# A change to a kernel

A Trainium2 kernel in Tile. Each change is traced through the code before it is run; then its result is given, and at the end why.

## The inputs

From the reference program:

~~~python
D_MODEL = 1024
BATCH = 1
SEQ = 256
DEPTH = 2
HEAD_DIM = 64
A_HEADS = 4
IDX_HEADS = 8
IDX_DIM = 64
DSA_TOPK_MAX = 256
DSA_IDX_SCALE = (IDX_HEADS ** -0.5) * (IDX_DIM ** -0.5)
B_HEADS = 4
MOBA_BLOCK = 256
MOBA_TOPK = 3
MOBA_Q_CHUNK = 64
C_HEADS = 8
Q_BLOCK = 128
D_FF = 2816
ROPE_THETA = 10000.0
RMS_EPS = 1e-6
A_WIDTH = A_HEADS * HEAD_DIM
B_WIDTH = B_HEADS * HEAD_DIM
C_WIDTH = C_HEADS * HEAD_DIM
MIX_WIDTH = A_WIDTH + B_WIDTH + C_WIDTH
IN_SIZES = (A_WIDTH, HEAD_DIM, HEAD_DIM, IDX_HEADS * IDX_DIM, IDX_DIM, IDX_HEADS,
            B_WIDTH, B_WIDTH, B_WIDTH,
            C_WIDTH, C_WIDTH, C_WIDTH, C_HEADS, C_WIDTH)
IN_WIDTH = sum(IN_SIZES)
kernel_name = "hybrid_dsa_moba_fox_macaron"
_drawn_inputs = setup_inputs
def setup_inputs(seed: int = 0) -> dict:
    key = jax.random.key(seed)
    ks = jax.random.split(key, 24)
    def w(k, shape, fan_in):
        return jax.random.normal(k, shape, jnp.float32) * (fan_in ** -0.5)
    def gain(k, shape):
        return 1.0 + 0.05 * jax.random.normal(k, shape, jnp.float32)
    return {
        "x": jax.random.normal(ks[0], (BATCH, SEQ, D_MODEL), jnp.float32),
        "ffn1_norm": gain(ks[1], (DEPTH, D_MODEL)),
        "ffn1_w_gate": w(ks[2], (DEPTH, D_MODEL, D_FF), D_MODEL),
        "ffn1_w_up": w(ks[3], (DEPTH, D_MODEL, D_FF), D_MODEL),
        "ffn1_w_down": w(ks[4], (DEPTH, D_FF, D_MODEL), D_FF),
        "mix_norm": gain(ks[5], (DEPTH, D_MODEL)),
        "w_in": w(ks[6], (DEPTH, D_MODEL, IN_WIDTH), D_MODEL),
        "forget_bias": jax.random.uniform(ks[7], (DEPTH, C_HEADS), jnp.float32, 1.0, 4.0),
        "a_q_norm": gain(ks[8], (DEPTH, HEAD_DIM)),
        "a_k_norm": gain(ks[9], (DEPTH, HEAD_DIM)),
        "b_q_norm": gain(ks[10], (DEPTH, HEAD_DIM)),
        "b_k_norm": gain(ks[11], (DEPTH, HEAD_DIM)),
        "c_q_norm": gain(ks[12], (DEPTH, HEAD_DIM)),
        "c_k_norm": gain(ks[13], (DEPTH, HEAD_DIM)),
        "w_out": w(ks[14], (DEPTH, MIX_WIDTH, D_MODEL), MIX_WIDTH),
        "ffn2_norm": gain(ks[15], (DEPTH, D_MODEL)),
        "ffn2_w_gate": w(ks[16], (DEPTH, D_MODEL, D_FF), D_MODEL),
        "ffn2_w_up": w(ks[17], (DEPTH, D_MODEL, D_FF), D_MODEL),
        "ffn2_w_down": w(ks[18], (DEPTH, D_FF, D_MODEL), D_FF),
    }
def setup_inputs(seed=0):
    import zlib
    import numpy as np
    out = dict(_drawn_inputs(seed))
    spreads = {}
    factors = {'a_q_norm': 6.051,
     'a_k_norm': 5.381,
     'b_q_norm': 6.539,
     'b_k_norm': 7.018,
     'c_q_norm': 6.051,
     'c_k_norm': 5.632}
    for name, (base, spread) in spreads.items():
        noise = np.random.default_rng([zlib.crc32(name.encode()), seed]).standard_normal(out[name].shape)
        drawn = base * np.exp(spread * noise) if base else spread * noise
        out[name] = __import__('jax').numpy.asarray(drawn.astype(out[name].dtype))
    for name, factor in factors.items():
        out[name] = (out[name] * factor).astype(out[name].dtype)
    return out
~~~

## The kernel

This version passes the check below. Parts that the changes do not touch are left out, as marked.

~~~python
import itertools
from contextlib import ExitStack
import numpy as np
import concourse.bass as bass
import concourse.tile as tile
from concourse import mybir
from concourse._compat import with_exitstack
F32 = mybir.dt.float32
F32R = mybir.dt.float32r
I32 = mybir.dt.int32
AF = mybir.ActivationFunctionType
ALU = mybir.AluOpType
AX = mybir.AxisListType
PSUM = bass.MemoryType.PSUM
P = 128
S = 256
D = 1024
KT = D // P
DFF = 2816
NF = DFF // P
DEPTH = 2
HD = 64
TOPK = 64
EPS = 1e-6
NEG = -1e30
IDX_SCALE = (8 ** -0.5) * (64 ** -0.5)
RSQRT_MAGIC = 1597463007.0 - (1 << 22) - (1 << 30)
RAW_BUFS = 5
SPLIT_BUFS = 8
HID_BUFS = 6
DOWN_LAG = 4
WARM = 6
BRIDGE = 3
P_BUFS = 4
EARLY = "Q S q m0 e0 m1 e1 m2 e2 b0 b1 m3 B0 B1 e3 j"
AC_ORDER = """
# ... lines 37 to 42 left out
B_TURN, A_ROPE, B_STEP, A_ROOT, A_TURN, SUMS_STEP, TOP_STEP, A_STEP = 18, 18, 20, 21.3, 28.5, 21, 15, 30
CHUNKS = [
# ... lines 45 to 53 left out
OUT_ORDER = [2, 3, 0, 1, 4, 5, 6, 7]
class Weights:
    def __init__(self, tc, raw_pool, split_pool):
        self.nc = tc.nc
        self.raw_pool, self.split_pool = raw_pool, split_pool
        self.raws, self.units = [], []
        self.raw_tiles, self.split_tiles, self.srcs = {}, {}, {}
        self.left = []
        self.by_hand = 0
        self.n_dma = self.n_raw_done = self.n_split = self.n_low = self.n_used = 0
    def add_raw(self, shape, parts):
        self.raws.append((shape, parts))
        self.left.append(0)
        return len(self.raws) - 1
    def add_unit(self, raw, view, n, shape):
        self.units.append((raw, view, n, shape))
        self.left[raw] += 1
    def issue(self):
        while self.n_dma < len(self.raws) and self.n_dma < self.n_raw_done + RAW_BUFS:
            shape, parts = self.raws[self.n_dma]
            n = shape[0] * shape[1]
            t = self.raw_pool.tile([P, 2048], F32, name="raw", tag="raw")
            self.raw_tiles[self.n_dma] = t[:, :n].rearrange("p (a b) -> p a b", a=shape[0])
            if self.n_dma >= self.by_hand:
                for i in range(len(parts)):
                    self.load(self.n_dma, i)
            self.n_dma += 1
    def load(self, raw, i):
        at, src = self.raws[raw][1][i]
        self.nc.sync.dma_start(self.raw_tiles[raw][at], src)
    def pump(self, count=1, low=None):
        for _ in range(count):
            if self.n_split - self.n_used >= SPLIT_BUFS - 1:
                return
            if self.n_split < len(self.units):
                self.high()
            if self.n_low < self.n_split - (self.n_split < len(self.units)):
                self.low(low)
    def high_tiles(self):
        raw, view, n, shape = self.units[self.n_split]
        src = view(self.raw_tiles[raw])
        h = self.split_pool.tile([P, 1024], F32R, name="wh", tag="wh")
        l = self.split_pool.tile([P, 1024], F32R, name="wl", tag="wl")
        hv = h[:, :n].rearrange("p (a b) -> p a b", a=shape)
        lv = l[:, :n].rearrange("p (a b) -> p a b", a=shape)
        self.split_tiles[self.n_split] = (hv, lv)
        self.srcs[self.n_split] = src
        self.n_split += 1
        return src, hv, lv
    def high(self):
        src, hv, _ = self.high_tiles()
        self.nc.scalar.copy(hv, src)
    def low(self, engine=None):
        hv, lv = self.split_tiles[self.n_low]
        (engine or self.nc.vector).tensor_tensor(lv, self.srcs[self.n_low], hv.bitcast(F32), op=ALU.subtract)
        self.low_done()
    def low_done(self):
        del self.srcs[self.n_low]
        raw = self.units[self.n_low][0]
        self.n_low += 1
        self.left[raw] -= 1
        if self.left[raw] == 0:
            self.n_raw_done += 1
            self.issue()
    def unit(self, i):
        assert self.n_low > i
        return self.split_tiles[i]
    def take(self):
        while self.n_low <= self.n_used:
            self.low()
        r = self.split_tiles.pop(self.n_used)
        self.n_used += 1
        return r
@with_exitstack
def kernel_body(ctx: ExitStack, tc: tile.TileContext, x, ffn1_norm, ffn1_w_gate, ffn1_w_up, ffn1_w_down,
# ... lines 129 to 131 left out
    cp = ctx.enter_context(tc.tile_pool(name="cp", bufs=1))
    raw_pool = ctx.enter_context(tc.tile_pool(name="raw", bufs=RAW_BUFS))
    split_pool = ctx.enter_context(tc.tile_pool(name="split", bufs=SPLIT_BUFS))
    xp = ctx.enter_context(tc.tile_pool(name="xp", bufs=1))
    hp = ctx.enter_context(tc.tile_pool(name="hp", bufs=HID_BUFS))
    tp = ctx.enter_context(tc.tile_pool(name="tp", bufs=9))
    sm = ctx.enter_context(tc.tile_pool(name="sm", bufs=4))
    at = ctx.enter_context(tc.tile_pool(name="at", bufs=1))
    pp = ctx.enter_context(tc.tile_pool(name="pp", bufs=4))
    psum = ctx.enter_context(tc.tile_pool(name="psum", bufs=4, space=PSUM))
    dp = ctx.enter_context(tc.tile_pool(name="dp", bufs=1, space=bass.MemoryType.DRAM))
    ctx.enter_context(tc.manual_schedule())
    V, A, G, T = nc.vector, nc.scalar, nc.gpsimd, nc.tensor
    def bank(tag):
        return psum.tile([P, 512], F32, name="ps_" + tag, tag=tag)
    def turn(ps, i, src):
        for e, b in enumerate(ps):
            r = slice(64 * e, 64 * e + 64)
            T.transpose(b[:, 64 * i:64 * i + 64], src[r], ident[r, r])
    def turned(ps, dst, copies):
        for e, copy in enumerate(copies):
            d = dst[..., 64 * e:64 * e + 64]
            n = 64
            for k in d.shape[1:-1]:
                n *= k
            src = ps[e][:, :n]
            if len(d.shape) == 3:
                src = src.rearrange("p (b j) -> p b j", j=64)
            else:
                src = src.rearrange("p (a b j) -> p a b j", a=d.shape[1], j=64)
            copy(d, src)
    def by_block(ap):
        return ap.rearrange("p h (t c) -> p (h t) c", c=P)
    def tmp(n):
        return tp.tile([P, 512], F32, name="tmp", tag="tmp")[:, :n]
    trunk = xp.tile([P, 2, D], F32, name="trunk")
    cst = cp.tile([P, 384], F32, name="cst")
    ident = cp.tile([P, P], F32, name="ident")
    rows, more_rows = tmp(P)[:16], tmp(P)[:32]
    gT = cp.tile([P, 48], F32, name="gT")
    def load_gains(to, g, eng):
        eng.dma_start(to, g.rearrange("l (k p) -> (l k) p", p=P))
    def turn_gains():
        ps = bank("gu")
        T.transpose(ps[:, :16], rows, ident[:16, :16])
        V.tensor_copy(gT[:, 0:16], ps[:, :16])
    ones = cp.tile([P, P], F32, name="ones")
    G.memset(ones, 1.0)
    minus_half = cp.tile([P, 32], F32, name="minus_half")
    G.memset(minus_half, -0.5)
    G.affine_select(out=ident, in_=ones, pattern=[[-1, P]], compare_op=ALU.is_equal, fill=0.0, base=0,
                    channel_multiplier=1)
    def load_x(mp):
        cols = slice(256 * mp, 256 * mp + 256)
        nc.sync.dma_start(trunk[:, :, cols], x[0].rearrange("(t p) d -> p t d", p=P)[:, :, cols])
    load_x(0)
    load_gains(rows, ffn1_norm, nc.scalar)
    A.activation(tmp(P), ones, AF.Exp)
    def head_gains(l):
        gb = at.tile([P, 4, HD], F32, name="gb", tag="sg")
        for i, g in enumerate((a_q_norm, a_k_norm, b_q_norm, b_k_norm)):
            nc.sync.dma_start(gb[:, i], bass.AP(tensor=g.tensor, offset=g.offset + l * HD, ap=[[0, P], [1, HD]]))
        return gb
    W = Weights(tc, raw_pool, split_pool)
    def add_ffn(wg, wu, wd, first=False):
        gsrc, usrc, dsrc = (w.rearrange("(k p) c -> p k c", p=P) for w in (wg, wu, wd))
        rid = {}
        def half(kind, i):
            j = i // 2
            if (kind, j) not in rid:
                if kind == "d":
                    rid[kind, j] = W.add_raw((2, D), [(np.s_[:], dsrc[:, 2 * j:2 * j + 2, :])])
                else:
                    src = gsrc if kind == "g" else usrc
                    src = src[:, :, 256 * j:256 * j + 256]
                    cuts = [np.s_[:]]
                    if first and j < 2:
                        cuts = ([np.s_[:, 0:2], np.s_[:, 2:4], np.s_[:, 4:8]],
                                [np.s_[:, :, 0:P], np.s_[:, :, P:2 * P]])[j]
                    rid[kind, j] = W.add_raw((KT, 256), [(c, src[c]) for c in cuts])
            o = i % 2
            if kind == "d":
                W.add_unit(rid[kind, j], lambda r, o=o: r[:, o:o + 1, :], D, 1)
            elif first and j == 0:
                W.add_unit(rid[kind, j], lambda r, o=o: r[:, 4 * o:4 * o + 4], D, 4)
            else:
                W.add_unit(rid[kind, j], lambda r, o=o: r[:, :, o * P:(o + 1) * P], D, KT)
        for f in range(NF):
            half("g", f)
            half("u", f)
            if f == NF - 1:
                half("d", f - 1 - DOWN_LAG)
            if DOWN_LAG <= f != NF - 2:
                half("d", f - DOWN_LAG)
        for k in range(NF - DOWN_LAG, NF):
            half("d", k)
    def add_mixer(wi, wo):
        isrc = wi.rearrange("(k p) c -> p k c", p=P)
        osrc = wo.rearrange("(k p) c -> p k c", p=P)
        for _, cols in CHUNKS:
            n = sum(c[1] for c in cols)
            for hf in range(2):
                r = W.add_raw((4, n), [(np.s_[:, :, o:o + w], isrc[:, 4 * hf:4 * hf + 4, c:c + w])
                                       for c, w, o in cols])
                for i in range(2):
                    W.add_unit(r, lambda r, i=i: r[:, 2 * i:2 * i + 2, :], 2 * n, 2)
        for j in range(0, 8, 2):
            k0 = OUT_ORDER[j]
            r = W.add_raw((2, D), [(np.s_[:], osrc[:, k0:k0 + 2, :])])
            for i in range(2):
                W.add_unit(r, lambda r, i=i: r[:, i:i + 1, :], D, 1)
    for l in range(DEPTH):
        add_ffn(ffn1_w_gate[l], ffn1_w_up[l], ffn1_w_down[l], l == 0)
        add_mixer(w_in[l], w_out[l])
        add_ffn(ffn2_w_gate[l], ffn2_w_up[l], ffn2_w_down[l])
    W.by_hand = 4
# ... lines 248 to 264 left out
    W.issue()
    fb = cp.tile([P, DEPTH, 8], F32, name="fb")
    gc = cp.tile([P, 2, DEPTH], F32, name="gc")
    def load_small():
        nc.sync.dma_start(cst, const)
        nc.sync.dma_start(fb, bass.AP(tensor=forget_bias.tensor, offset=forget_bias.offset,
                                      ap=[[0, P], [8, DEPTH], [1, 8]]))
        for i, g in enumerate((c_q_norm, c_k_norm)):
            for e in range(2):
                nc.sync.dma_start(gc[HD * e:HD * (e + 1), i], g.rearrange("l d -> d l"))
    future = cst[:, 0:P]
    cs = cst[:, P:3 * P].rearrange("p (t c) -> p t c", t=2)
    causal = cp.tile([P, 3 * P], F32, name="causal")
    cqa = [at.tile([P, 8, HD], F32, name=f"cqa{t}", tag=f"cqa{t}") for t in range(2)]
    cka = [at.tile([P, 8, HD], F32, name=f"cka{t}", tag=f"cka{t}") for t in range(2)]
    va = [at.tile([P, 8, HD], F32, name=f"va{t}", tag=f"va{t}") for t in range(2)]
    lf = at.tile([P, 2, 8], F32, name="lf", tag="lf")
    sums_of = dp.tile([8, S], F32, name="sums_of")
    vA = [at.tile([P, HD], F32, name=f"vA{t}", tag=f"vA{t}") for t in range(2)]
    vB = [at.tile([P, 4, HD], F32, name=f"vB{t}", tag=f"vB{t}") for t in range(2)]
    def mm(o, l, r, start, stop):
        T.matmul(o, l, r, start=start, stop=stop, skip_group_check=True)
    def mm3(o, lhs, rhs, start, stop):
        mm(o, lhs[0], rhs[0], start, False)
        mm(o, lhs[0], rhs[1], False, False)
        mm(o, lhs[1], rhs[0], False, stop)
    def rsqrt(dst, src, per, n, tag):
        y = sm.tile([P, 32], F32, name="y_" + tag, tag="y_" + tag, bufs=1)[:, :n]
        V.tensor_scalar(dst, src, per, EPS, op0=ALU.mult, op1=ALU.add)
        G.tensor_tensor(y, dst, minus_half[:, :n], op=ALU.pow)
        return y
    class Norm:
        def __init__(self, which, l):
            self.col = 16 * which + 8 * l
            self.x = xp.tile([P, KT, 2, S], F32R, name="xhl", tag="xhl")
            self.h, self.l = self.x[:, :, 0], self.x[:, :, 1]
            self.ss = sm.tile([P, 4], F32, name="ss4", tag="ss4")
        def high(self, m, src):
            A.activation(self.h[:, m], src, AF.Copy, scale=gT[:, self.col + m:self.col + m + 1])
        def low(self, m, src):
            V.scalar_tensor_tensor(self.l[:, m], src, gT[:, self.col + m:self.col + m + 1],
                                   self.h[:, m].bitcast(F32), op0=ALU.mult, op1=ALU.subtract)
        def turn(self, mp):
            ps = bank("acc").rearrange("p (m s) -> p m s", m=2)
            for t in range(2):
                for i in range(2):
                    T.transpose(ps[:, i, t * P:(t + 1) * P], trunk[:, t, (2 * mp + i) * P:(2 * mp + i + 1) * P], ident)
            return ps
        def half(self, c):
            ps = [self.turn(2 * c + i) for i in range(2)]
            srcs = [(4 * c + i, ps[i // 2][:, i % 2]) for i in range(4)]
            for m, src in srcs:
                self.high(m, src)
            for m, src in srcs:
                self.low(m, src)
            for t in range(2):
                self.squares(t, c)
        def squares(self, t, c):
            A.activation(tmp(512), trunk[:, t, 512 * c:512 * c + 512], AF.Square,
                         accum_out=self.ss[:, 2 * c + t:2 * c + t + 1])
        def sums(self):
            a = sm.tile([P, 2], F32, name="msq", tag="msq")
            V.tensor_tensor(a, self.ss[:, 0:2], self.ss[:, 2:4], op=ALU.add)
            self.r = rsqrt(a, a, 1.0 / D, 2, "n")
        def broadcast(self, more=False):
            ps = bank("acc")
            for t in range(2):
                T.transpose(ps[:, t * P:(t + 1) * P], self.r[:, t:t + 1].to_broadcast([P, P]), ident)
            if more:
                T.transpose(ps[:, S:S + 32], more_rows, ident[:32, :32])
            self.rb = xp.tile([P, S], F32, name="rb", tag="rb")
            A.copy(self.rb, ps[:, :S])
            if more:
                A.copy(gT[:, 16:48], ps[:, S:S + 32])
    def tokens(o, q, hid, w, start, stop, cols=slice(0, 512)):
        t, c = q % 2, q // 2
        mm3(o, [h[:, t * P:(t + 1) * P] for h in hid], [v[:, 0, 512 * c + cols.start:512 * c + cols.stop] for v in w],
            start, stop)
    def residual(q, ps, factor, cols=slice(0, 512)):
        t, c = q % 2, q // 2
        d = trunk[:, t, 512 * c + cols.start:512 * c + cols.stop]
        V.scalar_tensor_tensor(d, ps, factor, d, op0=ALU.mult, op1=ALU.add)
        return d
    def ffn(norm, nxt, aside=None, first=False):
        hid = {}
        def down(k):
            w = W.take()
            for q in range(4):
                tokens(acc[q], q, hid[k], w, k == 0, False)
            del hid[k]
        def finish(ks):
            ws = [(k, W.take()) for k in ks]
            dst = out[0].rearrange("(t p) d -> p t d", p=P)
            for q in range(4):
                for c in ((0, 512),) if q < 3 else ((0, 256), (256, 512)):
                    c = slice(*c)
                    o = bank("gu")[:, :S] if c.start else acc[q][:, c]
                    if c.start:
                        residual(q, acc[q][:, c], 0.25, c)
                    for k, w in ws:
                        tokens(o, q, hid[k], w, c.start > 0 and k == ks[0], k == ks[-1], c)
                    d = residual(q, o, 0.25, c)
                    at = 512 * (q // 2) + c.start
                    nc.sync.dma_start(dst[:, q % 2, at:at + c.stop - c.start], d)
        class Pair:
            def __init__(self, ws=None):
                self.ws = ws or [[[v[:, k] for k in range(KT)] for v in W.take()] for _ in range(2)]
                self.ps = [bank("gu").rearrange("p (a b) -> p a b", a=2) for _ in range(2)]
            def wide(self, ks):
                for w, ps in zip(self.ws, self.ps):
                    for k in ks:
                        mm(ps, w[0][k], norm.x[:, k], k == 0, False)
            def narrow(self, ks):
                for w, ps in zip(self.ws, self.ps):
                    for k in ks:
                        mm(ps[:, 0], w[1][k], norm.h[:, k], False, k == KT - 1)
            def swapped(self, between):
                for w, ps in zip(self.ws, self.ps):
                    for k in range(KT):
                        mm(ps[:, 0], w[1][k], norm.h[:, k], k == 0, False)
                between()
                for w, ps in zip(self.ws, self.ps):
                    for k in range(KT):
                        mm(ps, w[0][k], norm.x[:, k], False, k == KT - 1)
                return self.ps
            def both(self, ks=range(KT)):
                self.wide(ks)
                self.narrow(ks)
                return self.ps
        def summed(ps):
            o = tmp(S)
            A.copy(o, ps[:, 1])
            V.tensor_tensor(o, ps[:, 0], o, op=ALU.add)
            return o
        def gated(t_):
            V.tensor_tensor(t_, t_, norm.rb, op=ALU.mult)
            th = tmp(S)
            A.activation(th, t_, AF.Tanh, scale=0.5)
            return t_, th
        def hidden(f, t_, th, u, pumps=1):
            late = f >= NF - 2
            V.tensor_tensor(t_, u, t_, op=ALU.mult)
            hh = hp.tile([P, S], F32R, name="hh", tag="hh")
            hl = hp.tile([P, S], F32R, name="hl", tag="hl")
            (V.tensor_copy if late else A.copy)(hh, t_)
            if not late:
                W.pump(pumps)
            V.tensor_tensor(hl, t_, hh.bitcast(F32), op=ALU.subtract)
            if late:
                W.pump(pumps)
            hid[f] = (hh, hl)
        def silu(t_, th):
            V.scalar_tensor_tensor(t_, th, 1.0, t_, op0=ALU.add, op1=ALU.mult)
            V.tensor_tensor(t_, t_, norm.rb, op=ALU.mult)
        def opening():
            low = [W.high_tiles() for _ in range(2)]
            p0, p1 = (Pair([[[v[:, k, f * P:(f + 1) * P] for k in range(4)] for v in (h, l)] for _, h, l in low])
                      for f in range(2))
            def split(i, m, high, E):
                src, h, l = low[i]
                ks = slice(2 * m, 2 * m + 2)
                high(h[:, ks], src[:, ks])
                E.tensor_tensor(l[:, ks], src[:, ks], h[:, ks].bitcast(F32), op=ALU.subtract)
            def wide(i, k):
                for p in (p0, p1):
                    mm(p.ps[i], p.ws[i][0][k], norm.x[:, k], k == 0, False)
            def narrow(i, k):
                for p in (p0, p1):
                    mm(p.ps[i][:, 0], p.ws[i][1][k], norm.h[:, k], False, False)
            def turn(mp):
                ps = []
                for m in (2 * mp, 2 * mp + 1):
                    ps.append(bank("acc")[:, :S])
                    for t in range(2):
                        T.transpose(ps[-1][:, t * P:(t + 1) * P], trunk[:, t, m * P:(m + 1) * P], ident)
                return ps
            def parts(mp, ps):
                for i in range(2):
                    norm.high(2 * mp + i, ps[i])
                for i in range(2):
                    norm.low(2 * mp + i, ps[i])
            def squares(c):
                for t in range(2):
                    norm.squares(t, c)
            xT = turn(0)
            warm_up(BRIDGE)
            for m in range(2):
# ... lines 452 to 457 left out
                if m:
                    xT = turn(2)
                for k in ks:
                    narrow(0, k)
                if m:
                    squares(0)
                    parts(2, xT)
                xT = turn(2 * m + 1)
                for k in ks:
                    wide(1, k)
# ... lines 468 to 470 left out
            for _ in range(2):
                W.low_done()
                W.take()
            src, h, _ = W.high_tiles()
            G.tensor_copy(h, src)
# ... lines 476 to 478 left out
            squares(1)
            high = [W.take() for _ in range(2)]
            for f, p in enumerate((p0, p1)):
                for w, u in zip(p.ws, high):
                    for part, v in zip(w, u):
                        part.extend(v[:, k, f * P:(f + 1) * P] for k in range(4))
            return p0, p1
        lo, hi = range(KT // 2), range(KT // 2, KT)
        if first:
            p0, p1 = opening()
        else:
            p0, p1 = Pair(), Pair()
            p0.wide(lo)
            norm.half(1)
            p0.narrow(lo)
            p1.both(lo)
        W.pump()
        norm.sums()
        (g0, u0), (g1, u1) = p0.both(hi), p1.ps
        W.pump()
        g0, u0 = summed(g0), summed(u0)
        W.pump()
        p1.wide(hi)
        norm.broadcast(first)
        p1.narrow(hi)
        W.pump()
        t_, th = gated(g0)
        if not first:
            W.pump()
        silu(t_, th)
        hidden(0, t_, th, u0, int(not first))
        acc = [bank("acc") for _ in range(4)]
        for f in range(1, NF):
            last = f == NF - 1
            def lagging():
                if DOWN_LAG <= f != NF - 2:
                    down(f - DOWN_LAG - last)
            if f == 1:
                g, u = g1, u1
            elif f % 2:
                g, u = Pair().swapped(lagging)
            else:
                p = Pair()
                p.wide(range(KT))
                lagging()
                p.narrow(range(KT))
                g, u = p.ps
            if last:
                W.pump()
            low_first = first and f == 1
            g = summed(g)
            if low_first:
                W.low()
            if not last:
                u = summed(u)
            t_, th = gated(g)
            if last:
                W.low()
                down(f - DOWN_LAG)
            else:
                if low_first:
                    W.high()
                else:
                    W.pump()
                if f == 1:
                    lagging()
                if f >= DOWN_LAG:
                    W.pump()
            silu(t_, th)
            hidden(f, t_, th, summed(u) if last else u, 3 if last else 1 + (first and f in (2, 3)))
            if f == 4 and first:
                load_small()
            if f == 8 and aside:
                aside()
        ks = list(range(NF - DOWN_LAG, NF))
        return tail(acc, hid, ks, 0.25, nxt) if nxt else finish(ks)
    def tail(acc, rhs, ks, factor, make_norm):
        nxt = make_norm()
        ws = dict(zip(ks, [W.take() for _ in ks]))
        for q in range(4):
            for k in ks:
                tokens(acc[q], q, rhs[k], ws[k], False, k == ks[-1])
            residual(q, acc[q], factor)
            if q == 2:
                nxt.half(0)
        W.pump()
        return nxt
    tab = at.tile([P, 4, 2, 2, HD], F32, name="tab")
    gq = at.tile([P, HD], F32, name="gq")
    def mixer_tables(l):
        gb = head_gains(l)
        for i in range(4):
            g = gb[:, i]
            if i % 2 == 0:
                G.tensor_scalar(gq, g, HD ** -0.5, None, op0=ALU.mult)
                g = gq
            gs = g[:, None, :].to_broadcast([P, 2, HD])
            G.tensor_tensor(tab[:, i, 0], cs[:, :, 0:64], gs, op=ALU.mult)
            G.tensor_tensor(tab[:, i, 1, :, 0:32], cs[:, :, 64:96], gs[:, :, 32:64], op=ALU.mult)
            G.tensor_tensor(tab[:, i, 1, :, 32:64], cs[:, :, 96:128], gs[:, :, 0:32], op=ALU.mult)
    def mixer(l, norm, nxt):
        side, count = [], itertools.count()
        step = [0]
        def at_step(n, fn):
            side.append((n, next(count), fn))
        def run_side():
            due = sorted(x for x in side if x[0] <= step[0])
            for x in due:
                x[2]()
            side[:] = [x for x in side if x[0] > step[0]]
        def heads(ap, n):
            return ap.rearrange("p (h d) -> p h d", h=n)
        def rope(x, ta, tb, E=G):
            n = x.shape[1]
            bc = lambda a: a[:, None, :].to_broadcast([P, n, a.shape[1]])
            b = tp.tile([P, S], F32, name="swapped", tag="swapped", bufs=2)
            b = heads(b[:, :n * HD], n)
            G.tensor_tensor(b[:, :, 0:32], x[:, :, 32:64], bc(tb[:, 0:32]), op=ALU.mult)
            G.tensor_tensor(b[:, :, 32:64], x[:, :, 0:32], bc(tb[:, 32:64]), op=ALU.mult)
            E.tensor_tensor(x, x, bc(ta), op=ALU.mult)
            E.tensor_tensor(x, x, b, op=ALU.add)
        def scale_heads(dst, x, rs):
            n = dst.shape[1]
            wide = x.to_broadcast([P, n, HD]) if x.shape[1] < n else x
            G.tensor_tensor(dst, wide, rs[:, :, None].to_broadcast([P, n, HD]), op=ALU.mult)
        def squares(ps, t, n):
            sq = tmp(64 * n)
            A.activation(sq, ps, AF.Square, scale=norm.r[:, t:t + 1])
            return heads(sq, n)
        def square_sums(ss, sq):
            V.tensor_reduce(ss, sq, axis=AX.X, op=ALU.add)
        def head_rs(ss, n, tag):
            return rsqrt(ss, ss, 1.0 / HD, n, tag)
        def minus(rs, n, tag):
            m = sm.tile([P, 32], F32, name="minus_" + tag, tag="minus_" + tag, bufs=1)[:, :n]
            G.tensor_scalar(m, rs, -1.0, None, op0=ALU.mult)
            return m
        def evac(dst, ps, t, scale=None):
            A.activation(dst, ps, AF.Copy, scale=norm.r[:, t:t + 1])
        def pairs_T(dst, *xs):
            ps = [bank("acc") for _ in range(2)]
            i = itertools.count()
            for x in xs:
                for j in range(0, x[0].shape[1], P):
                    for t in range(2):
                        turn(ps, next(i), x[t][:, j:j + P])
            turned(ps, by_block(dst), (A.copy, A.copy))
        def products(bs, cols, q, k, start):
            for e, b in enumerate(bs):
                rows_ = slice(HD * e, HD * (e + 1))
                mm(b[:, cols], q[rows_], k[rows_], start, True)
        st = {}
        def post_iq(ps):
            rot = [[hp.tile([P, S], F32, name="iqr", tag="hl") for _ in range(2)] for t in range(2)]
            for t in range(2):
                for jj in range(2):
                    evac(rot[t][jj], ps[t][:, jj * S:(jj + 1) * S], t)
                    rope(heads(rot[t][jj], 4), cs[:, t, 0:64], cs[:, t, 64:128], V)
            def turn_iq():
                st["iqT"] = at.tile([P, 4, S], F32, name="iqT", tag="kT")
                pairs_T(st["iqT"], *[[rot[t][jj] for t in range(2)] for jj in range(2)])
            at_step(9, turn_iq)
        def post_ib(ps):
            ss = sm.tile([P, 2, 4], F32, name="ssbq", tag="ss")
            st["iw"] = at.tile([P, 2, 8], F32, name="iw", tag="iw")
            fg = at.tile([P, 2, 8], F32, name="fg", tag="fg")
            la = at.tile([P, 2, 8], F32, name="la", tag="la")
            small = [at.tile([P, 80], F32, name=f"ix{t}", tag=f"ix{t}") for t in range(2)]
            rot = [hp.tile([P, S], F32, name="bqr", tag="hl") for _ in range(2)]
            ikd = [at.tile([P, 2, HD], F32, name=f"ikd{t}", tag=f"kd{t}") for t in range(2)]
# ... lines 649 to 658 left out
            for t in range(2):
                evac(rot[t], ps[t][:, 72:328], t)
                sq.append(squares(ps[t][:, 72:328], t, 4))
                rope(heads(rot[t], 4), tab[:, 2, 0, t], tab[:, 2, 1, t])
            def bq_norm():
                for t in range(2):
                    square_sums(ss[:, t], sq[t])
                st["rb"] = minus(head_rs(ss.rearrange("p t h -> p (t h)"), 8, "bq"), 8, "b")
            at_step(9, bq_norm)
            st["bq"] = rot
            def log_sigmoid():
                A.activation(la, fg, AF.Abs)
                A.activation(la, la, AF.Exp, scale=-1.0)
                A.activation(la, la, AF.Ln, bias=1.0)
                A.activation(small[0][:, 0:1], ones[:, 0:1], AF.Exp)
            at_step(SUMS_STEP - 3, log_sigmoid)
            def forget():
                V.scalar_tensor_tensor(lf, fg, 0.0, la, op0=ALU.min, op1=ALU.subtract)
            at_step(SUMS_STEP - 2, forget)
            st["ikT"] = at.tile([P, 1, S], F32, name="ikT", tag="qs")
            def turn_ik():
                ps = bank("acc")[:, :S]
                for t in range(2):
                    T.transpose(ps[:, t * P:(t + 1) * P], ikd[t].rearrange("p a b -> p (a b)"), ident)
                A.copy(st["ikT"][:, 0], ps)
            at_step(10, turn_ik)
            def index(t):
                n = P * (t + 1)
                per = 4 // (t + 1)
                bs = [[bank("acc") for _ in range(2)] for _ in range(t + 1)]
                for j in range(4):
                    i = j % per
                    products(bs[j // per], slice(i * n, (i + 1) * n), st["iqT"][:, j, t * P:(t + 1) * P],
                             st["ikT"][:, 0, :n], i == 0)
                sc = st["score"][t]
                for g, pair in enumerate(bs):
                    rl = [tmp(512) for _ in pair]
                    for r, b in zip(rl, pair):
# ... lines 697 to 702 left out
            def index_begin():
                st["score"] = [at.tile([P, P * (t + 1)], F32, name=f"score{t}", tag=f"score{t}") for t in range(2)]
                st["cmask"] = [causal[:, 0:P], causal[:, P:]]
            at_step(10, index_begin)
            at_step(11, lambda: index(1))
            at_step(B_TURN - 0.1, lambda: index(0))
            def topk(t):
                m8 = sm.tile([P, 8], F32, name="m8", tag="m8")
                V.max(out=m8, in_=st["score"][t])
                V.match_replace(out=st["score"][t], in_to_replace=m8, in_values=st["score"][t], imm_value=-3e38)
            def amask():
                am = at.tile([P, 3 * P], F32, name="amask", tag="amask")
                V.tensor_scalar(am[:, P:2 * P], st["score"][1][:, 0:P], -2e38, None, op0=ALU.is_gt)
                for t in range(2):
                    V.scalar_tensor_tensor(am[:, 2 * t * P:(2 * t + 1) * P], st["score"][t][:, t * P:(t + 1) * P],
                                           -2e38, future, op0=ALU.is_gt, op1=ALU.max)
                V.tensor_scalar(am, am, NEG, None, op0=ALU.mult)
                st["amask"] = am
            for r in range(TOPK // 8):
                at_step(TOP_STEP + 2 * r, lambda: topk(1))
                at_step(TOP_STEP + 4 + 1.4 * r, lambda: topk(0))
            at_step(A_STEP - 0.5, amask)
            def cumsum():
                b = bank("acc")[:8, :S]
                for t in range(2):
                    T.transpose(b[:, t * P:(t + 1) * P], lf[:, t], ident)
                st["sums"] = tmp(S)[:8]
                V.tensor_tensor_scan(st["sums"], ones[:8, 0:1].to_broadcast([8, S]), b, 0.0, op0=ALU.mult,
                                     op1=ALU.subtract)
            def sums_out():
                nc.sync.dma_start(sums_of, st["sums"])
            def sums_in():
                low, high = (at.tile([P, 4, 2, P], F32, name="later" + k, tag=k) for k in ("kT", "later"))
                first = tab.rearrange("p a b t d -> p (a b t d)").rearrange("p (h c) -> p h c", c=P)
                st["later"], st["first"] = (low, high), first
                src = sums_of
                for dst, h, n in ((first, 0, P), (low, 0, S), (high, 4, S)):
                    to = dst.rearrange("p h b c -> p h (b c)") if n == S else dst
                    k = to.shape[1]
                    nc.sync.dma_start(to, bass.AP(tensor=src.tensor, offset=src.offset + h * S,
                                                    ap=[[0, P], [S, k], [1, n]]))
# ... lines 744 to 746 left out
            for i in range(2):
                at_step(A_STEP - 2, lambda i=i: causal_part(i))
        def causal_part(i):
            x = st["first"][:, 2 * i:2 * i + 4] if i % 2 == 0 else st["later"][i // 2][:, :, 1]
            (V if i > 1 else G).tensor_tensor(x, x, causal[:, None, 0:P].to_broadcast([P, 4, P]), op=ALU.add)
        def post_a(ps):
            ss = sm.tile([P, 2, 5], F32, name="ssa", tag="ss")
            rot = [hp.tile([P, S], F32, name="aqr", tag="hl") for _ in range(2)]
            ak = [at.tile([P, 1, HD], F32, name=f"ak{t}", tag=f"ak{t}") for t in range(2)]
            akd = [at.tile([P, 2, HD], F32, name=f"akd{t}", tag=f"kd{t}") for t in range(2)]
            sq = []
            for t in range(2):
                evac(rot[t], ps[t][:, :256], t)
                evac(ak[t][:, 0], ps[t][:, 256:320], t)
                evac(vA[t], ps[t][:, 320:384], t)
                sq.append(squares(ps[t][:, :320], t, 5))
            def a_rope(t):
                rope(heads(rot[t], 4), tab[:, 0, 0, t], tab[:, 0, 1, t])
                rope(ak[t], tab[:, 1, 0, t], tab[:, 1, 1, t])
            for t in range(2):
                at_step(A_ROPE + t, lambda t=t: a_rope(t))
            def a_norm():
                for t in range(2):
                    square_sums(ss[:, t], sq[t])
                rs = head_rs(ss.rearrange("p t h -> p (t h)"), 10, "a")
                for t in range(2):
                    scale_heads(akd[t], ak[t], rs[:, 5 * t + 4:5 * t + 5])
                st["ra"] = minus(rs, 10, "a")
            at_step(A_ROOT, a_norm)
            def a_turn():
                st["aT"] = at.tile([P, 3, S], F32, name="aT", tag="qs")
                for dst, xs in ((st["aT"][:, 0:2], [[r[:, P * j:P * (j + 1)] for r in rot] for j in range(2)]),
                                (st["aT"][:, 2:3], [[d.rearrange("p a b -> p (a b)") for d in akd]])):
                    ps = bank("acc")[:, :S * len(xs)]
                    for j, x in enumerate(xs):
                        for t in range(2):
                            T.transpose(ps[:, S * j + P * t:S * j + P * (t + 1)], x[t], ident)
                    A.copy(dst, ps.rearrange("p (j s) -> p j s", s=S))
            at_step(A_TURN, a_turn)
        def post_b(ps):
            ss = sm.tile([P, 2, 4], F32, name="ssbk", tag="ss")
            rot = [hp.tile([P, S], F32, name="bkr", tag="hl") for _ in range(2)]
            sq = []
            for t in range(2):
                evac(rot[t], ps[t][:, :256], t)
                evac(vB[t], heads(ps[t][:, 256:512], 4), t)
                sq.append(squares(ps[t][:, :256], t, 4))
                rope(heads(rot[t], 4), tab[:, 3, 0, t], tab[:, 3, 1, t])
            def bk_norm():
                for t in range(2):
                    square_sums(ss[:, t], sq[t])
                rs = head_rs(ss.rearrange("p t h -> p (t h)"), 8, "bk")
                for t in range(2):
                    x = heads(rot[t], 4)
                    scale_heads(x, x, rs[:, 4 * t:4 * t + 4])
            def bk_turn():
                st["bT"] = at.tile([P, 4, S], F32, name="bT", tag="kT")
                pairs_T(st["bT"], st["bq"], rot)
            at_step(13, bk_norm)
            at_step(B_TURN, bk_turn)
            def qk_b(kind, h):
                return st["bT"][:, h // 2], st["bT"][:, 2 + h // 2]
            st["B"] = run_heads([("B", h) for h in range(4)], qk_b, lambda i, fn: at_step(B_STEP + i, fn))
        c_ss = at.tile([P, 2, 2, 8], F32, name="c_ss", tag="c_ss")
        def c_sums(i, dst, ps, when):
            sq = []
            for t in range(2):
                evac(dst[t], heads(ps[t], 8), t)
                sq.append(squares(ps[t], t, 8))
            def sums():
                for t in range(2):
                    square_sums(c_ss[:, i, t], sq[t])
                rs = head_rs(c_ss[:, i].rearrange("p t h -> p (t h)"), 16, "ck" if i == 0 else "cq")
                for t in range(2):
                    scale_heads(dst[t], dst[t], rs[:, 8 * t:8 * t + 8])
            at_step(when, sums)
        def post_ck(ps):
            c_sums(0, cka, ps, 20.3)
        def post_cq(ps):
            c_sums(1, cqa, ps, 25)
        def post_cv(ps):
            for t in range(2):
                evac(va[t], heads(ps[t], 8), t)
        def post_cg(ps):
            st["cg"] = ps
        def half_root():
            st["hr"] = sm.tile([P, 2], F32, name="hr", tag="hr")
            V.tensor_scalar(st["hr"], norm.r, 0.5, None, op0=ALU.mult)
        at_step(5, half_root)
        def tanh():
            ps, hr = st.pop("cg"), st["hr"]
            sg = at.tile([P, 2, 512], F32, name="sg", tag="sg")
            for t in range(2):
                A.activation(sg[:, t], ps[t], AF.Tanh, scale=hr[:, t:t + 1])
            st["sg"] = sg
        def run_heads(hs, qk, emit=None):
# ... lines 843 to 846 left out
            def scores(p):
                kind, h = hs[2 * p]
                q, k = qk(kind, h)
                pair = bs[2 * p], bs[2 * p + 1] = [bank("gu" if kind == "C" or kind == "A" and p else "acc") for _ in range(2)]
                for cols, qs, ks in blocks:
                    products(pair, cols, q[:, qs], k[:, ks], cols.start == 0)
            def masks(i):
# ... lines 854 to 861 left out
                nm = sm.tile([P, 2], F32, name="nm", tag="nm")
# ... lines 863 to 870 left out
            def exps(i):
                s, nm = pj[i]
                p = pp.tile([P, 3 * P], F32, name="p", tag="p", bufs=P_BUFS)
                if i // 2 not in sums:
                    sums[i // 2] = sm.tile([P, 2, 2], F32, name="sums", tag="ri")
                for t, c in enumerate((slice(0, P), slice(P, 3 * P))):
                    A.activation(p[:, c], s[:, c], AF.Exp, bias=nm[:, t:t + 1], scale=-1.0,
                                 accum_out=sums[i // 2][:, t, i % 2:i % 2 + 1])
                pj[i] = p
            def roots(p):
                r = sums[p]
                V.reciprocal(r, r)
                if p in divided:
                    return
                wide[p] = tmp(S).rearrange("p (t e d) -> p t e d", t=2, e=2)
                (G if emit else V).tensor_copy(wide[p], r[:, :, :, None].to_broadcast([P, 2, 2, HD]))
            def divide(i, eng=A):
                for t, c in enumerate((slice(0, P), slice(P, 3 * P))):
                    x, r = pj[i][:, c], sums[i // 2][:, t, i % 2:i % 2 + 1]
                    if eng is A:
                        A.activation(x, x, AF.Copy, scale=r)
                    else:
                        eng.tensor_scalar(x, x, r, None, op0=ALU.mult)
            def flip(p, ps=None):
                ps = flipped[p] = ps or [bank(tag) for _ in range(2)]
                for e in range(2):
                    x = pj.pop(2 * p + e)
                    for j in range(3):
                        turn(ps, 3 * e + j, x[:, j * P:(j + 1) * P])
                if p in wide:
                    r = wide.pop(p).rearrange("p t e d -> p t (e d)")
                    for t in range(2):
                        turn(ps, 6 + t, r[:, t])
            def spread(p):
                both = pp.tile([P, 8, P], F32, name="pT", tag="pT", bufs=2)
# ... lines 906 to 916 left out
            def values(p):
                kind, h = hs[2 * p]
                b = op[p] = bank(tag)[:, :S]
                ds = pt.pop(p)
                for t in range(2):
                    qs = slice(t * P, S)
                    for j, d in enumerate(ds):
                        v = vA[t] if kind == "A" else (vB if kind == "B" else va)[t][:, h + j]
                        mm(b[HD * j:HD * (j + 1), qs], v, d[:, 2 * t * P:2 * P + t * P], t == 0, t == 1)
            def outT(p):
# ... lines 927 to 933 left out
                if k < 6:
                    hh = hp.tile([P, S], F32R, name="oh", tag="hh")
                    hl = hp.tile([P, S], F32R, name="ol", tag="hl")
                else:
                    both = tp.tile([P, 512], F32R, name="ohl", tag="tmp")
# ... lines 939 to 944 left out
            def low(p):
                hl, o, hh, eng = high.pop(p)
                eng.tensor_tensor(hl, o, hh.bitcast(F32), op=ALU.subtract)
# ... lines 948 to 955 left out
        def qk_ac(kind, h):
            if kind == "A":
                return st["aT"][:, h // 2], st["aT"][:, 2]
            return late_sb[:, 0, h // 2], late_sb[:, 1, h // 2]
        hs = [("A", h) for h in range(4)] + [("C", h) for h in range(8)]
        scores, masks, exps, roots, divide, flip, spread, values, outT = run_heads(hs, qk_ac)
        def both_scores(_):
            for fn in (scores, st["B"][0]):
                for p in range(2):
                    fn(p)
        todo = dict(S=both_scores, D=divide, d=lambda i: divide(i, V), s=scores, m=masks, e=exps, n=roots, F=flip, y=spread, v=values, o=outT,
                    Q=lambda _: W.high(), q=lambda _: W.high(), j=lambda _: W.low(),
                    b=lambda p: st["B"][1](p), B=lambda p: st["B"][2](p), T=lambda _: tanh(), w=causal_part)
        def do(text):
            for word in text.split():
                todo[word[0]](int(word[1:] or 0))
# ... lines 972 to 998 left out
        acc = [bank("acc") for _ in range(4)]
        late_sb = xp.tile([P, 3, 4, S], F32, name="cT", tag="xhl")
        st["gate"] = late_sb[:, 2]
        after = {}
        first = W.n_used
        def left(j):
            for q in range(2):
                tokens(acc[q], q, oT[OUT_ORDER[j]], W.unit(first + j), j == 0, j == 7)
        def right(j):
            w = W.take()
            for q in range(2, 4):
                tokens(acc[q], q, oT[OUT_ORDER[j]], w, j == 0, j == 7)
        def last_right(q):
            if q == 2:
                after["units"] = [W.take() for _ in range(3)]
            for j, w in zip(range(5, 8), after["units"]):
                tokens(acc[q], q, oT[OUT_ORDER[j]], w, False, j == 7)
            residual(q, acc[q], 1.0)
        def c_T(g):
            for i, src in enumerate((cqa, cka)):
                flat = [x.rearrange("p h d -> p (h d)") for x in src]
                for j in range(2):
                    for t in range(2):
                        turn(acc[2:], 4 * i + 2 * j + t, flat[t][:, (2 * g + j) * P:(2 * g + j + 1) * P])
        def c_out(g):
            for i in range(2):
                d = late_sb[:, i, 2 * g:2 * g + 2].rearrange("p h (t c) -> p (h t) c", c=P)
                for e in range(2):
                    to = d[..., HD * e:HD * (e + 1)]
                    src = acc[2 + e][:, S * i:S * (i + 1)].rearrange("p (b j) -> p b j", j=HD)
                    if i:
                        (A.copy if e else V.tensor_copy)(to, src)
                    elif e:
                        A.activation(to, src, AF.Copy, scale=gc[:, 0, l:l + 1])
                    else:
                        V.tensor_scalar(to, src, gc[:, 0, l:l + 1], None, op0=ALU.mult)
        def gate_T(_):
            for j in range(4):
                for t in range(2):
                    turn(acc[2:], 2 * j + t, st["sg"][:, t, j * P:(j + 1) * P])
        def gate_out(_):
            turned(acc[2:], by_block(late_sb[:, 2]),
                   (lambda d, src: V.tensor_scalar(d, src, 0.5, 0.5, op0=ALU.mult, op1=ALU.add),
                    lambda d, src: A.activation(d, src, AF.Copy, bias=0.5, scale=0.5)))
        def residuals(_):
            for q in range(2):
                residual(q, acc[q], 1.0)
            after["norm"] = nxt()
        def norm_T(_):
            after["ps"] = [after["norm"].turn(i) for i in range(2)]
        def norm_out(_):
            n, ps = after["norm"], after["ps"]
            for m in range(4):
                n.high(m, ps[m // 2][:, m % 2])
            for m in range(4):
                n.low(m, ps[m // 2][:, m % 2])
            for t in range(2):
                n.squares(t, 0)
# ... lines 1057 to 1061 left out
    def before_mixer(l):
        if l == 0:
            V.memset(causal[:, P:2 * P], 0.0)
            for t in range(2):
                V.tensor_scalar(causal[:, 2 * t * P:(2 * t + 1) * P], future, NEG, None, op0=ALU.mult)
            V.tensor_tensor(gc[:, 0], gc[:, 0], gc[:, 1], op=ALU.mult)
            V.tensor_scalar(gc[:, 0], gc[:, 0], HD ** -0.5, None, op0=ALU.mult)
        mixer_tables(l)
    warm = bank("gu")
    def warm_up(n, begin=False):
        for i in range(n):
            mm(warm[:, :P], ones, ones, begin and i == 0, i == n - 1)
# ... lines 1074 to 1080 left out
_INS = ["x", "ffn1_norm", "ffn1_w_gate", "ffn1_w_up", "ffn1_w_down", "mix_norm", "w_in", "forget_bias",
        "a_q_norm", "a_k_norm", "b_q_norm", "b_k_norm", "c_q_norm", "c_k_norm", "w_out",
        "ffn2_norm", "ffn2_w_gate", "ffn2_w_up", "ffn2_w_down"]
def _constants(np):
    inv = (1.0 / np.power(10000.0, np.arange(0, HD, 2, dtype=np.float64) / HD)).astype(np.float32)
    ang = np.arange(S, dtype=np.float32)[:, None] * inv[None, :]
    c, s = np.cos(ang), np.sin(ang)
    rot = np.concatenate([c, c, -s, s], axis=1).astype(np.float32).reshape(2, P, P)
    i = np.arange(P)
    return np.ascontiguousarray(np.concatenate([i[None, :] > i[:, None], rot[0], rot[1]], axis=1), dtype=np.float32)
def kernel(**inputs):
# ... lines 1092 to 1096 left out
    for name in _INS + ["const"]:
        a = _constants(np) if name == "const" else np.ascontiguousarray(inputs[name])
        arrays[f"in_{name}_dram"] = a
        args.append(nc.dram_tensor(f"in_{name}_dram", a.shape, mybir.dt.from_np(a.dtype),
                                   kind="ExternalInput").ap())
    args.append(nc.dram_tensor("out_0_dram", (1, S, D), F32, kind="ExternalOutput").ap())
# ... lines 1103 to 1107 left out
~~~

## The check

Each version is built for the chip and then run in the instruction-level simulator with its race detector on. The run must end, and the outputs must be finite and agree with the reference within bounds. A version can fail by a data race, a semaphore race, a deadlock, NaN or inf, wrong values, a read of memory that it has not written, or a refusal by the build. The simulator fills memory that was never written with NaN and refuses most reads of bytes that still belong to an earlier tile. Tile gives a tile its slot at its first write; tiles of one tag take their slots in the order in which the code first writes them, while other ready work may be reordered; a deadlock over slots is found when the kernel is built. The race detector takes semaphore waits and drains, with what follows from them, as order. Queue order serves between TensorE's matmuls and transposes, except in the row-tile case below; on another engine it does not order a compute instruction's write after an earlier compute instruction's read, whatever the distance. It also counts as data races, when nothing orders them, two engines on one PSUM bank and 32-partition quadrant, reads included; two matmuls from different row tiles of one tiling mode into one bank and quadrant; and two Pool instructions in which different Q7 cores both read or both write the same 16 partitions, the cores being counted from each operand's start partition. A wait on an engine's compute instruction covers its earlier compute instructions. Most reads of SBUF or PSUM bytes last written under another tensor's name are refused, padding included.

## Change 1, to the kernel above

~~~diff
--- before.py
+++ after.py
@@ -349,8 +349,14 @@
         hid = {}
         def down(k):
             w = W.take()
-            for q in range(4):
-                tokens(acc[q], q, hid[k], w, k == 0, False)
+            for i in range(4):
+                for j, (a, b) in enumerate(((0, 0), (0, 1), (1, 0))):
+                    for e in range(2):
+                        q = (i + 2 * e) % 4
+                        t, c = q % 2, q // 2
+                        r = slice(64 * e, 64 * e + 64)
+                        mm(acc[q], hid[k][a][r, t * P:(t + 1) * P], w[b][r, 0, 512 * c:512 * c + 512],
+                           k == 0 and i < 2 and j == 0, False)
             del hid[k]
         def finish(ks):
             ws = [(k, W.take()) for k in ks]
~~~

### Trace

1. The single hunk rewrites `down(k)` in `ffn`. Four `tokens` calls (12 matmuls with K=128) become 24 matmuls with K=64, from partitions 0:64 (e=0) or 64:128 (e=1) of `hid[k]` (tags "hh", "hl") and `w` (tags "wh", "wl"). They write `acc[q]`, four PSUM tiles of tag "acc", each [128, 512] fp32, one bank. `start` becomes `k == 0 and i < 2 and j == 0`. No new tile, pool or tag.

2. Loop by hand, `q = (i + 2 * e) % 4`, three j per i, e innermost:
 - i=0: acc0 rows 0:64, acc2 rows 64:128, alternating, matmuls 1 to 6.
 - i=1: acc1 low, acc3 high, matmuls 7 to 12.
 - i=2: acc2 low, acc0 high, matmuls 13 to 18.
 - i=3: acc3 low, acc1 high, matmuls 19 to 24.
 Each bank receives both halves of K for all three products (0,0), (0,1), (1,0), which match `mm3`. `t, c = q % 2, q // 2` and the column slices match `tokens` with `cols=slice(0, 512)`. The sum is complete.

3. Are the start flags right? For k=0, j=0: i=0 starts acc0 (e=0) and acc2 (e=1); i=1 starts acc1 and acc3. Each is the first matmul into its bank, writing all 512 columns and 128 partitions. At i=2, 3 `i < 2` is false, so those add. Is `down(0)` the first call? `lagging` at f=4 gives `down(4 - 4 - False)` = `down(0)`. At f=19 it is `down(15)`, f=20 is skipped by `f != NF - 2`, f=21 gives `down(16)` and then `down(17)`. `ks` = 18..21 go to `tail` or `finish`. The values come out right if the matmuls are ordered.

4. Operand legality. lhsT is `hid[k][a][r, t*P:(t+1)*P]`, [64, 128] F32R in SBUF; rhs is `w[b][r, 0, ...]`, [64, 512] F32R, `w` being the [P, 1, 1024] view of a "d" unit. Both start at partition 64·e. The Trainium skill, "TensorE: Matmul & The Clock Gate", requires the row tile position to match the operands' start partition, at 0/32/64/96; 0 and 64 satisfy it. The output starts at partition 0 and fills one bank. The Trainium skill does not say whether float32r restricts row tiling, so a refusal stays possible but is not supported by a line.

5. Writers before reads. `hh` is written in `hidden` by `(V.tensor_copy if late else A.copy)(hh, t_)` and `hl` by `V.tensor_tensor(hl, ...)`, all 128 partitions. `W.take()` runs `self.low()` until the unit's both parts are issued. The same bytes are read under the same names as before, only in halves.

6. Do two row tiles write one bank and quadrant? Neighbours within one i go to different banks: acc0 low beside acc2 high. Across i they do not stay apart. acc0 is written from row tile 0 by matmuls 1, 3, 5 and from row tile 64 by 14, 16, 18. acc2 is written from row tile 64 by 2, 4, 6 and from row tile 0 by 13, 15, 17. M=128, so all four quadrants are written each time, and both are in the same 64-row tiling mode. The Trainium skill, "PSUM — Partial Sum Buffer", states that different row tiles cannot access one bank at once and that software must synchronise them. The check gives queue order no value across row tiles and counts this pair as a race, with no allowance for distance.

7. Does a wait order 6 before 13, or 5 before 14? Tile's bank tracking serialises pairs of two engines; two TensorE instructions get queue order only. Matmuls 7 to 13 read `hid[k]` and `w` parts already read in matmuls 1 to 6 (hh, hl, wh, wl all appear by j=2). At k=0, matmuls 7 and 8 first write acc1 and acc3 and may wait for those slots' release. Those waits concern earlier users of the banks (Norm turns, `broadcast`), all issued before matmul 1, so they cannot follow matmul 6. For k≥1 no slot wait exists. `mm` passes only `start`, `stop`, `skip_group_check=True`; the diff adds no drain or wait. The pair stands unordered.

8. Contrast with existing row-tile code: `turn` writes `ps[e]` from rows 64·e and `products` writes `bs[e]` from rows 64·e, one bank per row tile. The new rotation breaks that mapping at i=2.

9. Removed waits and slots. The removed `tokens` calls carried dependencies on `hid[k]`, `w` and `acc`, which the new matmuls carry equally. `W.take()` and `del hid[k]` are unchanged, so the slot order of the hidden and weight tiles is the same and no cycle arises. Parts of `opening` and `kernel` are left out; nothing above rests on them.

10. Weighing: sums, flags and reads hold. A build refusal of float32r at K=64 would come first but is only possible. The cross-row-tile writes into acc2 and acc0 occur on every schedule, first in `down(0)` of layer 0's first FFN at matmul 13. The forecast is a data race on a PSUM bank.

Verdict before the run: it fails with a data race (chance of passing: 7 in 100).

### Result

The version failed with a data race.

~~~text
PsumBankConflict: PSUM bank conflict (core 0): PE WRITE(ps_acc_344) and the earlier PE WRITE(ps_acc_344) both use PSUM bank 6, partitions 0-31, and nothing orders them: the earlier instruction is PE instruction #179 and engine PE is only synchronized with PE instructions through #125. PSUM collision: two Tensor Engine matmuls from different row tiles (stationary operands at SBUF partitions 64 and 0, tiling mode 64x128) write the same PSUM bank quadrant (partitions 0-127 and 0-127) without ordering. The PE array runs different row tiles of one tiling mode concurrently; on trn2 this is NRT error 1004 (PSUM_COLLISION) at 4 or more fp32 columns per matmul and silently wrong sums at 1-2 columns.
Prior Instruction I-521 :  PE Matmult out=[dt.float32@ps_acc_344_set:[[512, 128], [1, 512]]] in=[dt.float32r@wh_415_set+66048:[[1024, 64], [1, 512]], dt.float32r@hl_339_set+16384:[[256, 64], [1, 128]]] start_tensor_calc=False stop_tensor_calc=False tile_size=(64, 128) tile_position=(64, 0) 
Current Instruction I-528 :  PE Matmult out=[dt.float32@ps_acc_344_set:[[512, 128], [1, 512]]] in=[dt.float32r@wh_415_set+512:[[1024, 64], [1, 512]], dt.float32r@hh_338_set:[[256, 64], [1, 128]]] start_tensor_calc=False stop_tensor_calc=False tile_size=(64, 128) tile_position=(0, 0) 
~~~

## Trying a fix

Steps 6 and 7 found it: I-521 is matmul 6 (row 64, `hl_339`), I-528 matmul 13 (row 0, `hh_338`), both on acc2, `ps_acc_344`. Eight bank-halves exceed four acc banks, so a repair needs a real wait or an explicit drain at each change of row tile, successive `down` calls included.

~~~diff
--- before.py
+++ after.py
@@ -350,8 +350,10 @@
         def down(k):
             w = W.take()
-            for i in range(4):
+            for i in (0, 1, 3, 2):
+                if i == 3:
+                    V.tensor_copy(norm.ss[:, 0:1], acc[(3 + 2 * k) % 4][:, 0:1])
                 for j, (a, b) in enumerate(((0, 0), (0, 1), (1, 0))):
                     for e in range(2):
-                        q = (i + 2 * e) % 4
+                        q = (i + 2 * e + 2 * k) % 4
                         t, c = q % 2, q // 2
                         r = slice(64 * e, 64 * e + 64)
~~~

The copy waits for matmul 12; matmul 13 overwrites the column it read, so it waits for the copy, covering all four banks. Alternating by `k` keeps each bank's row tile across calls. `norm.ss` is dead after `norm.sums()`, so no space is added, and all waits point backwards. The chief risks are the detector's view of a full-array matmul following a row tile in `tail` or `finish`, and the reading of an open group; `finish` already reads columns 256:512 of `acc[3]` with no stop on those columns. Chance of passing: 85 in 100.

The patched version passed the check.

The run confirms that one wait per `down` call, with the row tiles alternating by `k`, satisfies the check; the patched version was not run on a chip. It also shows that the full-array matmuls after a row tile, and here, where `mm` passes `skip_group_check=True`, the read of an open group, are accepted. The patch cures the fault and keeps the paired row tiles. It gives up overlap between the two phases, and the copy holds the Vector queue. No run tested the alternation alone.

## Why change 1 failed

The rule is in the Trainium skill, "PSUM — Partial Sum Buffer": different row tiles cannot access one bank at once, and software must synchronise them. Before the change, `tokens` used all 128 partitions of K, so no two row tiles met in an `acc` bank and queue order served.

On a chip nothing guarantees the order; overlapping writes 512 columns wide raise error 1004. Whether they overlap with six matmuls between them is not run.

The trace in hindsight. Steps 6 and 7 decided it and hold: one listed the row tiles per bank over the whole loop, the other looked for a wait and found none. The doubt of step 4 is settled for the build, which accepted float32r at K=64, since the run reached `tile_size=(64, 128)` matmuls. The message does not name k, but its #179 is matmul 6 of `down(0)` when the PE instructions are counted from the start, so `down(0)` in step 10 holds. Step 7 rested on Tile's treatment of two TensorE instructions, which the message bears out: synchronised through #125, while the earlier matmul is #179. The passing run showed no second fault.

To carry over. When a change splits a matmul's K over partition halves, list for every PSUM bank which row tiles write it over the whole loop, not only between neighbours. Each switch between row tiles of one tiling mode on the same bank and 32-partition quadrant needs a semaphore wait or a drain, or a chain of waits through another engine; queue order does not serve.
